# A change to a kernel

A Trainium2 kernel in raw Bass. Each change is traced through the code before it is run; then its result is given, and at the end why.

## The inputs

From the reference program:

~~~python
D_MODEL = 1024
BATCH = 1
SEQ = 256
DEPTH = 1
RET_HEADS = 4
RET_V_DIM = D_MODEL // 2 // RET_HEADS
RET_QK_DIM = RET_V_DIM // 2
RET_CHUNK = 128
ATT_HEAD_DIM = 64
ATT_HEADS = D_MODEL // 2 // ATT_HEAD_DIM
DILATED_CONFIGS = ((128, 1), (512, 4), (2048, 16))
N_EXPERTS = 16
EC_CAPACITY_FACTOR = 2
D_FF_EXPERT = 2048
RET_QK_W = RET_HEADS * RET_QK_DIM
RET_V_W = RET_HEADS * RET_V_DIM
ATT_W = ATT_HEADS * ATT_HEAD_DIM
MIX_WIDTH = RET_V_W + ATT_W
IN_PROJ_WIDTH = 2 * RET_QK_W + 2 * RET_V_W + 3 * ATT_W
RMS_EPS = 1e-6
GN_EPS = 1e-5
MASK_VALUE = -1e30
DEPTH_2 = 2
P_DIM = 256
D_FF = 2816
ML_HEADS = 4
ML_QK_DIM = 64
ML_V_DIM = 128
ML_CHUNK = 64
SW_Q_HEADS = 8
SW_KV_HEADS = 2
SW_HEAD_DIM = 64
WINDOW = 128
REL_BUCKETS = 32
REL_MAX_DIST = 128
EPS = 1e-6
ML_QK_W = ML_HEADS * ML_QK_DIM
ML_V_W = ML_HEADS * ML_V_DIM
SW_Q_W = SW_Q_HEADS * SW_HEAD_DIM
SW_KV_W = SW_KV_HEADS * SW_HEAD_DIM
_drawn_inputs = setup_inputs
def setup_inputs(seed=0):
    out = dict(first_inputs(seed))
    for name, value in second_inputs(seed + 1).items():
        if name != "x":
            out[name + "_2"] = value
    return out
def setup_inputs(seed=0):
    import zlib
    import numpy as np
    out = dict(_drawn_inputs(seed))
    spreads = {}
    factors = {'g_pre_mix': 3.146,
     'g_post_ffn': 8.0,
     'b_igate_2': 200.0,
     'ml_out_norm_2': 3.366,
     'q_norm_2': 8.0,
     'k_norm_2': 8.0,
     'sinks_2': 198.662,
     'ple_norm_2': 52.507,
     'rel_bias_2': 2.764,
     'ffn2_norm_2': 3.596}
    for name, (base, spread) in spreads.items():
        noise = np.random.default_rng([zlib.crc32(name.encode()), seed]).standard_normal(out[name].shape)
        drawn = base * np.exp(spread * noise) if base else spread * noise
        out[name] = __import__('jax').numpy.asarray(drawn.astype(out[name].dtype))
    for name, factor in factors.items():
        out[name] = (out[name] * factor).astype(out[name].dtype)
    return out
~~~

## The kernel

This version passes the check below. Parts that the changes do not touch are left out, as marked.

~~~python
import numpy as np
import concourse.bass as bass
from concourse import mybir
from contextlib import ExitStack
F32 = mybir.dt.float32
ROUNDED = mybir.dt.float32r
ALU = mybir.AluOpType
ACT = mybir.ActivationFunctionType
AX = mybir.AxisListType
P = 128
D = 1024
TOK = 256
NT = TOK // P
KT = D // P
# ... lines 15 to 17 left out
NE, CAP, FE = 16, 32, 2048
GROUP = 4
NQ = NE // GROUP
# ... lines 21 to 42 left out
FIRST_UNIT = {name: 4 * i for i, (name, _) in enumerate(IN_PIECES)}
# ... lines 44 to 51 left out
GROUP_SLOTS = GROUP * EXPERT_SLOTS
MOE_SLOTS = NE * EXPERT_SLOTS
# ... lines 54 to 75 left out
CONST_PARTS = [("ident", P), ("causal", NT * TOK), ("cap_iota", CAP), ("minus_row", ML_H * P),
# ... lines 77 to 85 left out
ONEHOT_AT = KT * NE + NQ * TOK
HN_SPLIT_AT = 6 * D + KT * NE * CAP
# ... lines 88 to 124 left out
class InOrder:
    def __init__(self, engine, program):
        self.engine, self.program, self.open = engine, program, False
# ... lines 128 to 131 left out
    def wait_ge(self, signal, value):
        self.settle()
        self.program.wait_ge(signal, value)
    def run(self, instruction, *args, **kwargs):
        self.settle()
        self.open = True
        return instruction(*args, **kwargs)
# ... lines 139 to 143 left out
def build(nc, a, const, skew, mod_rows, out):
    ctx = ExitStack()
    with ctx:
        S = Signals(nc, ctx)
# ... lines 148 to 170 left out
        spare = sb("spare", [P, 4])
# ... lines 172 to 183 left out
        onehot_rounded = nc.alloc_sbuf_tensor_at("onehot_rounded", [P, NT, NE, CAP], ROUNDED, offset=arena_at + 4 * ONEHOT_AT)
        PS = ctx.enter_context(nc.psum_tensor("PS", [P, 8, 512], F32))
# ... lines 186 to 188 left out
            def take(self, *dims):
                n = int(np.prod(dims))
                v = arena[:, self.at:self.at + n]
                self.at += n
                assert self.at <= ARENA, self.at
                if len(dims) == 2:
                    v = v.rearrange("p (a b) -> p a b", a=dims[0])
                elif len(dims) == 3:
                    v = v.rearrange("p (a b c) -> p a b c", a=dims[0], b=dims[1])
                return v
# ... lines 199 to 205 left out
        ident = con("ident")
# ... lines 207 to 237 left out
        ada_rows = [wide[:, 0, 0:512], wide[:, 0, 512:D], wide[:, 0, 0:512]]
        qkT = first.take(4, TOK)
        rv = first.take(NT, HALF)
        rg = first.take(NT, HALF)
        aqT = first.take(4, TOK)
        akT = first.take(4, TOK)
        av = first.take(NT, HALF)
        scores = first.take(4, NT * TOK)
        att_bias = early[:, 0:NT * TOK].rearrange("p (t n) -> p t n", t=NT)
        rep = early[0:SW_H, NT * TOK:NT * TOK + 3 * P]
        att_stat = first.take(3, ATT_H, NT)
        decay = arena[:, 0:RET_H * NT * TOK].rearrange("p (h n) -> p h n", h=RET_H)
        rg_tanh = rg
        rel = scores[:, 0:2, :]
# ... lines 252 to 258 stand in the diff
        xe = router.take(KT, CAP)
        aff = router.take(NT, NE)
        place = router.take(NT, NE)
        rt_stat = router.take(3, NT)
        top8 = router.take(8)
        affT = router.take(TOK)
        chosen = router.take(TOK)
        count = router.take(TOK)
        e_act = router.take(512)
        assert router.at <= 5 * D
        gate_f = mod[:, 5, :]
# ... lines 270 to 281 stand in the diff
        f_gu = ffn.take(2, TOK)
        lay = Region(0)
        gates = lay.take(8, TOK)
        gate_rows = lay.take(NT, 2 * ML_H)
        mqkT = lay.take(4, TOK)
        mva = lay.take(NT, ML_H, ML_DV + 1)
        mo = lay.take(NT, HALF)
        sq = lay.take(NT, HALF)
        sk = lay.take(NT, P)
        sv = lay.take(NT, P)
        sqT = hn[:, 0, :].rearrange("p (a n) -> p a n", a=4)
        skT = lay.take(2, TOK)
        ga = lay.take(NT, D)
        gb = lay.take(NT, D)
        sw_s = hn[:, 1, 0:6 * P].rearrange("p (a n) -> p a n", a=2)
# ... lines 297 to 311 left out
        def stage_units(off, slots, first=0, last=None):
            return range(2 * off + first, 2 * (off + slots) if last is None else 2 * off + last)
# ... lines 314 to 329 left out
        def _(sp):
# ... lines 331 to 343 left out
            def constant(name, dst, signal):
                at, n = CONST_AT[name]
                sp.dma_start(dst, const[0:dst.shape[0], at:at + n]).then_inc(S[signal], 16)
            def small_fills(name):
# ... lines 348 to 360 left out
                elif name == "av":
                    for i, gain in enumerate(("g_post_mix", "g_pre_ffn", "g_post_ffn")):
# ... lines 363 to 392 left out
            with sp.Fori(0, NQ) as q:
                for r in range(GROUP):
                    at = r * EXPERT_SLOTS
                    for part, w in enumerate(("w_gate_e", "w_up_e")):
                        rows = a[w][0, q * GROUP + r].rearrange("(p k) n -> p k n", k=KT)
                        for i in range(KT // 2):
                            big_fill(at + part * (KT // 2) + i, rows[:, 2 * i:2 * i + 2, :], q * GROUP_SLOTS)
                    rows = a["w_down_e"][0, q * GROUP + r].rearrange("(j p s) n -> p j s n", j=4, s=4)
                    for j in range(4):
                        big_fill(at + KT + j, rows[:, j, :, :], q * GROUP_SLOTS)
            for l in range(LAYERS):
                def layer_constants():
                    sp.wait_ge(S["skew_written"], 16)
                    sp.dma_start(band, bass.AP(skew.tensor, P, [[3 * P - 1, P], [3 * P * P, SW_H], [1, TOK]])).then_inc(
# ... lines 407 to 421 left out
                def ffn(pos, wi, wo, beside=None):
                    wi_l = a[wi][l].rearrange("(p k) n -> p k n", k=KT)
                    def step(i, at, before):
                        for part in range(2):
                            fill(at + part, wi_l[:, :, bass.ds(i * FFN_STEP + part * DFF, FFN_STEP)], before)
                        fill(at + 2, a[wo][l, bass.ds(i * FFN_STEP, FFN_STEP), :].rearrange(
# ... lines 428 to 431 left out
                    if beside is not None:
# ... lines 433 to 440 left out
                for j, (col, width) in enumerate(Z_PIECES):
# ... lines 442 to 449 left out
            sp.wait_ge(S["gain_full"], 16 * (LAYERS + 1))
            sp.wait_ge(S["x_layer"], NT * LAYERS + 1)
            sp.dma_start(out[0, 0:P, :], x[:, 0, :]).then_inc(S["stored"], 16)
            sp.wait_ge(S["x_half"], LAYERS)
            sp.dma_start(out[0, P:TOK, 0:512], x[:, 1, 0:512]).then_inc(S["stored"], 16)
            sp.wait_ge(S["x_layer"], NT * (LAYERS + 1))
            sp.dma_start(out[0, P:TOK, 512:D], x[:, 1, 512:D]).then_inc(S["stored"], 16)
            sp.wait_ge(S["stored"], 48)
        @block.gpsimd
        def _(pool):
            nc.gpsimd.memset(zeros[:, :], 0.0).then_inc(S["zeros"], 1)
            nc.gpsimd.memset(halves[:, :], -0.5).then_inc(S["halves"], 1)
            nc.gpsimd.memset(eps_rms[:, :], 1e-6).then_inc(S["halves"], 1)
            nc.gpsimd.memset(eps_group[:, :], 1e-5).then_inc(S["halves"], 1)
            nc.gpsimd.memset(scales[:, 0, :], 0.25).then_inc(S["halves"], 1)
# ... lines 465 to 471 stand in the diff
                n = src.shape[1]
                nc.gpsimd.tensor_tensor(src, src, eps[:, 0:n], ALU.add)
                nc.gpsimd.drain()
                nc.gpsimd.tensor_tensor(src, src, halves[:, 0:n], ALU.pow).then_inc(S[signal], 1)
            def row_root(name, l=0, src=ms[:, :]):
                inverse_root("mean_squares", norm_turn(name, l), src, eps_rms, "row_roots")
            pool.wait_ge(S["halves"], 5)
            for t in range(NT):
                row_root(f"pre{t}", 0, ms[:, t:t + 1])
            for i in range(2):
                pool.wait_ge(S["ada_row"], 2 + i)
                nc.gpsimd.dma_start(mod_rows[i].rearrange("(g n) -> g n", g=4), ada_rows[1 + i][0:P:32, :]).then_inc(
                    S["mod_written"], 16)
                pool.wait_ge(S["mod_written"], 16 * (i + 1))
# ... lines 486 to 489 left out
            for t in range(NT):
                row_root(f"post{t}", 0, ms_post[:, t:t + 1])
                row_root(f"moe{t}", 0, ms[:, t:t + 1])
# ... lines 493 to 507 left out
        def _(program):
# ... lines 509 to 514 left out
            program.dma_start(ident, const[:, 0:P]).then_inc(S["ident_full"], 16)
# ... lines 516 to 519 left out
            for i, name in enumerate(("ret_decay_fwd", "ret_decay_bwd")):
# ... lines 521 to 524 left out
            def two_banks(b):
                return PS[:, b:b + 2, :].rearrange("p b n -> p (b n)")
            def first_hi(*ns):
                for n in ns:
# ... lines 529 to 533 left out
                    activation(unit(0, n), first_part(n), ACT.Copy).then_inc(S["unit_hi"], 1)
# ... lines 535 to 540 left out
            activation(hn[:, 0, :], x[:, 0, :], ACT.Copy, scale=ms[:, 0:1]).then_inc(S["xn"], 1)
# ... lines 542 to 546 left out
            for k in range(KT):
                last = activation(hT[:, k, :], PS[:, k // 2, (k % 2) * TOK:(k % 2) * TOK + TOK], ACT.Identity,
                                  scale=scale_m[:, k:k + 1], bias=shift_m[:, k:k + 1])
                if k % 2 == 0:
                    last = activation(hT_split[:, 0, k, :], hT[:, k, :], ACT.Copy)
# ... lines 552 to 560 left out
            activation(akT.rearrange("p a n -> p (a n)"), two_banks(4), ACT.Copy).then_inc(S["cols_copied"], 1)
            act.wait_ge(S["rep"], 1)
            activation(rep, PS[0:SW_H, 6, 0:3 * P], ACT.Copy).then_inc(S["rep_copied"], 1)
            act.wait_ge(S["rep_copied"], 1)
            program.dma_start(skew.rearrange("h p n -> h p n"), rep.unsqueeze(1).to_broadcast([SW_H, P, 3 * P])).then_inc(
# ... lines 566 to 574 left out
            def att_copy(h):
# ... lines 576 to 578 left out
                activation(scores[:, 2 + h % 2, :], PS[:, 6, :], ACT.Copy).then_inc(S["att_pT"], 1)
# ... lines 580 to 588 left out
            activation(qkT.rearrange("p a n -> p (a n)"), two_banks(0), ACT.Copy).then_inc(S["cols_copied"], 1)
# ... lines 590 to 603 left out
            def y_hi(bank, k):
                activation(hT_split[:, 0, k:k + 2, :].rearrange("p k n -> p (k n)"), PS[:, bank, :], ACT.Copy).then_inc(
# ... lines 606 to 608 left out
            for turn, (bank, k) in enumerate(((0, 4), (1, 6), (4, 0), (5, 2))):
                act.wait_ge(S["first_T"], 3 + turn)
                y_hi(bank, k)
                if turn == 1:
# ... lines 613 to 615 left out
            for t in range(NT):
                act.wait_ge(S["mixed"], t + 1)
                square_sum(two_banks(2 * t), t, ms_post, unread(t))
                if t == 1:
                    act.wait_ge(S["first_T"], 7)
                    activation(hT[:, :, 0:P], two_banks(4).rearrange("p (k n) -> p k n", k=KT), ACT.Copy).then_inc(
# ... lines 622 to 624 left out
            activation(hn_split[:, 0, 0, :], hn[:, 0, :], ACT.Copy).then_inc(S["hn_hi"], 1)
            act.wait_ge(S["first_T"], 8)
            activation(hT[:, 0:4, P:TOK], PS[:, 6, :].rearrange("p (k n) -> p k n", k=4), ACT.Copy).then_inc(
                S["first_hT"], 1)
            activation(hn_split[:, 0, 1, :], hn[:, 1, :], ACT.Copy).then_inc(S["hn_hi"], 1)
            act.wait_ge(S["logits"], 1)
            act.wait_ge(S["logits_max"], 1)
            for t in range(NT):
                last = activation(aff[:, t, :], PS[:, 0, NE * t:NE * t + NE], ACT.Exp,
                                    bias=rt_stat[:, 0, t:t + 1], accum_out=rt_stat[:, 1, t:t + 1])
            last.then_inc(S["aff_exp"], 1)
            act.wait_ge(S["gathered"], 1)
            activation(group_rows[:, 0:512], PS[:, 6, :], ACT.Copy).then_inc(S["xeT"], 1)
            act.wait_ge(S["xe"], 1)
            for half in range(2):
                last = activation(xeT[:, 4 * half:4 * half + 4, 0:P], PS[:, 6 + half, :].rearrange("p (k n) -> p k n", k=4),
                                  ACT.Copy)
            last.then_inc(S["xeT"], 1)
            program.dma_start(p_("ffn1"), a["ffn1_norm_2"][0].rearrange("(p k) -> p k", k=KT)).then_inc(
                S["gain_full"], 16)
# ... lines 645 to 652 stand in the diff
                    act.wait_ge(S["big_used"], before + KT // 2)
                    activation(e_tanh, PS[:, 2, :], ACT.Tanh, scale=0.5).then_inc(S["e_tanh"], 1)
# ... lines 655 to 670 stand in the diff
                if u >= UNIT_BUFFERS or base > FIRST_UNITS:
                    act.wait_ge(S["unit_used"], base + (u - UNIT_BUFFERS + 1))
                if first_use:
                    act.wait_ge(S[f"slot{slot_pos % R}_full"], fills + 16 * (slot_pos // R + 1))
                activation(unit(0, u, *weights.shape[1:]), weights, ACT.Copy).then_inc(S["unit_hi"], 1)
            def halves_hi(us, width, base, fills):
                for u in us:
                    split_hi(u, half_slot(u, width)[0], POS_LAYER + u // 2, u % 2 == 0, base, fills)
            def gate_up_hi(off, c, base, fills):
                for part in range(2):
                    split_hi(2 * off + gate_unit(c) + part, gate_up_weights(POS_LAYER + off, c, part),
                             POS_LAYER + off + 3 * (c // 2) + part, c % 2 == 0, base, fills)
            def down_hi(off, c, base, fills):
                split_hi(2 * off + down_unit(c), down_weights(POS_LAYER + off, c),
                         POS_LAYER + off + 3 * (c // 2) + 2, c % 2 == 0, base, fills)
# ... lines 686 to 693 left out
            def norm_T_hi(name, l):
                for k in range(KT):
# ... lines 696 to 699 left out
                    activation(hT_split[:, 0, k, :], PS[:, turned_bank(name, k), (k // 4) * TOK:(k // 4) * TOK + TOK],
                               ACT.Copy, scale=1.0 if name == "mixed" else p_(name)[:, k:k + 1]).then_inc(S["hT_hi"], 1)
# ... lines 702 to 715 left out
            for l in range(LAYERS):
# ... lines 717 to 732 left out
                activation(up_first, two_banks(2), ACT.Copy).then_inc(S["up_copied"], 1)
# ... lines 734 to 737 left out
                for t in range(NT):
                    last = activation(gate_rows[:, t, :], PS[:, 4 + t, 0:2 * ML_H], ACT.Copy, scale=ms[:, t:t + 1])
                last.then_inc(S["z_copied"], 1)
                for t in range(NT):
                    last = activation(sq[:, t, 0:384], PS[:, 4 + t, 2 * ML_H:2 * ML_H + 384], ACT.Copy,
# ... lines 743 to 758 left out
                activation(sqT.rearrange("p a n -> p (a n)"), two_banks(6), ACT.Copy).then_inc(S["sqT"], 1)
# ... lines 760 to 769 left out
                def sw_copy(h):
# ... lines 771 to 773 left out
                    activation(sw_pT[:, h % 2, :], PS[:, h % 2, 0:3 * P], ACT.Copy).then_inc(S["sw_pT"], 1)
# ... lines 775 to 818 left out
                activation(a_split[:, 0, :, :].rearrange("p k n -> p (k n)"), two_banks(4), ACT.Copy).then_inc(
# ... lines 820 to 828 left out
                activation(hT_split[:, 0, 0:4, :].rearrange("p k n -> p (k n)"), two_banks(0), ACT.Copy).then_inc(
# ... lines 830 to 842 left out
                for t in range(NT):
# ... lines 844 to 850 left out
                    activation(ga[:, t, :], two_banks(4 + 2 * t), ACT.Tanh, scale=ms_scaled[:, t:t + 1]).then_inc(
                        S["ple_tanh"], 1)
        @block.vector
        def _(program):
# ... lines 855 to 859 left out
            def wide_of(v, n):
                return v.unsqueeze(len(v.shape)).to_broadcast(list(v.shape) + [n])
# ... lines 862 to 970 left out
            def y_lo(turn, bank, k):
                dve.wait_ge(S["h_rows"], KT + turn)
# ... lines 973 to 989 left out
            for t in range(NT):
# ... lines 991 to 995 left out
                dve.wait_ge(S["row_roots"], norm_turn(f"moe{t}"))
                stt(hn[:, t, :], hn[:, t, :], ms[:, t:t + 1], mod[:, 3, :], ALU.mult, ALU.add).then_inc(S["h_moe"], 1)
            def add_normed(gate, signal, apart):
                for t in range(NT):
# ... lines 1000 to 1003 left out
                    last.then_inc(S[signal], 1)
# ... lines 1005 to 1013 left out
            dve.run(V.tensor_reduce, rt_stat[:, 0, :], PS[:, 0, 0:NT * NE].rearrange("p (t e) -> p t e", t=NT), AX.X, ALU.max,
# ... lines 1015 to 1017 left out
            tt(aff, aff, wide_of(rt_stat[:, 2, :], NE), ALU.mult).then_inc(S["selected"], 1)
            dve.wait_ge(S["select_T"], 1)
            for i in range(CAP // 8):
                left = PS[0:NE, 1, 0:TOK] if i == 0 else affT[0:NE, :]
                dve.run(V.max, top8[0:NE, :], left)
                dve.run(V.match_replace, affT[0:NE, :], top8[0:NE, :], left, -1.0)
            ts(chosen[0:NE, :], affT[0:NE, :], -1.0, None, ALU.is_equal)
            dve.run(V.tensor_tensor_scan, count[0:NE, :], chosen[0:NE, :], zeros[0:NE, :], 0.0, ALU.add, ALU.add)
            tt(affT[0:NE, :], count[0:NE, :], chosen[0:NE, :], ALU.mult).then_inc(S["selected"], 1)
            dve.wait_ge(S["select_T"], 2)
            for first, last_e in ((0, GROUP), (GROUP, NE)):
                for t in range(NT):
                    last = tt(onehot_rounded[:, t, first:last_e, :],
                              con("cap_iota").unsqueeze(1).to_broadcast([P, last_e - first, CAP]),
                              wide_of(PS[:, 2, t * NE + first:t * NE + last_e], CAP), ALU.is_equal)
                last.then_inc(S["selected"], 1)
            dve.wait_ge(S["gathered"], 2)
            dve.run(V.tensor_copy, group_rows[:, 512:D], PS[:, 7, :]).then_inc(S["xeT"], 1)
            for half in range(2):
                dve.wait_ge(S["gathered"], 2 + half + 1)
                last = dve.run(V.tensor_copy, xe[:, 4 * half:4 * half + 4, :],
                               PS[:, 6 + half, :].rearrange("p (k n) -> p k n", k=4)[:, :, 0:CAP])
            last.then_inc(S["xe"], 1)
            for t in range(NT):
                last = tt(gated[:, t, :, :], onehot_rounded[:, t, :, :].bitcast(F32), wide_of(aff[:, t, :], CAP), ALU.mult)
            last.then_inc(S["selected"], 1)
            for k in range(1, KT, 2):
                dve.wait_ge(S["gathered"], 4 + k + 1)
# ... lines 1046 to 1064 stand in the diff
            add_normed(gate_f, "x_layer", 6)
            def row_of_roots(name, turn):
                dve.wait_ge(S["root_row"], turn)
                dve.run(V.tensor_copy, root_row, PS[:, ROOT_BANK[name], 0:TOK])
            def norm_T_rest(name, l, parts=range(KT)):
                for k in parts:
                    dve.wait_ge(S["hT_hi"], KT * split_turn(name, l) + (k + 1))
                    stt(hT_split[:, 1, k, :], PS[:, turned_bank(name, k), (k // 4) * TOK:(k // 4) * TOK + TOK],
                        1.0 if name == "mixed" else p_(name)[:, k:k + 1],
                        hT_split[:, 0, k, :].bitcast(F32), ALU.mult, ALU.subtract).then_inc(S["hT"], 1)
            def split_rest(u, weights, base):
                dve.wait_ge(S["unit_hi"], base + (u + 1))
                dims = weights.shape[1:]
                tt(unit(1, u, *dims), weights, unit(0, u, *dims).bitcast(F32), ALU.subtract).then_inc(
                    S["unit_split"], 1)
# ... lines 1080 to 1123 left out
            def add_rows(name, scale, signal, l, off, between=None):
                bank = 0 if name == "mixed" else 4
                for t in range(NT):
                    if t == 0:
                        dve.wait_ge(S["rows_done"], rows_turn(name, l))
                    else:
                        if between is not None:
                            between()
                        dve.wait_ge(S["unit_used"], FIRST_UNITS + l * LAYER_UNITS + 2 * off)
                    stt(x[:, t, :], PS[:, bank + 2 * t:bank + 2 * t + 2, :].rearrange("p b n -> p (b n)"), scale(t),
                        x[:, t, :], ALU.mult, ALU.add).then_inc(S[signal], 1)
            by_root = lambda t: ms_scaled[:, t:t + 1]
            for l in range(LAYERS):
# ... lines 1137 to 1160 left out
                tt(mqkT, PS[:, 6:8, :].rearrange("p b (a n) -> p (b a) n", a=2),
                   root_row.unsqueeze(1).to_broadcast([P, 4, TOK]), ALU.mult).then_inc(
# ... lines 1163 to 1172 left out
                for i, dst in enumerate((sq[:, :, 384:512], sk, sv)):
# ... lines 1174 to 1196 left out
                for u in range(2):
                    tt(kd_v[:, :, u, :], by16(sk), p_("k_gain").unsqueeze(1).to_broadcast([P, 4, DH]), ALU.mult)
                tt(by16(sq), by16(sq), p_("q_gain").unsqueeze(1).to_broadcast([P, 16, DH]),
# ... lines 1200 to 1246 left out
                for h in range(ML_H):
# ... lines 1248 to 1250 left out
                    tt(ml_w[:, h, :].rearrange("p (s n) -> p s n", s=NT), con("causal", NT),
                       m_h.unsqueeze(1).to_broadcast([P, NT, TOK]), ALU.add).then_inc(S["ml_arg"], 1)
# ... lines 1253 to 1346 left out
                for n in range(2):
                    dve.wait_ge(S["ple_up"], 2 * NT * l + 3 + n)
                    part = slice(512 * n, 512 * n + 512)
# ... lines 1350 to 1353 left out
        def _(pe):
            mm = nc.tensor.matmul
            def full(pos, fills=0):
                pe.wait_ge(S[f"slot{pos % R}_full"], fills + 16 * (pos // R + 1))
            def transpose_rows(name, src, need, l, alone=tuple(range(KT))):
                def turn(ks, t):
                    for k in ks:
                        last = nc.tensor.transpose(PS[:, turned_bank(name, k), (k // 4) * TOK + t * P:(k // 4) * TOK + (t + 1) * P],
                                                   src[:, t, k:D:KT], ident)
                    return last
                pe.wait_ge(S[need], NT * l + 1)
                turn(alone, 0)
                pe.wait_ge(S[need], NT * l + 2)
                for b in range(4):
                    turn([k for k in (b, b + 4) if k not in alone], 0) if b not in alone else None
                    turn((b, b + 4), 1).then_inc(S["turned"], 1)
            def row_of_roots(name, l):
                pe.wait_ge(S["row_roots"], norm_turn(name, l))
                for t in range(NT):
                    last = mm(PS[:, ROOT_BANK[name], t * P:(t + 1) * P], ms[:, t:t + 1].to_broadcast([P, P]), ident,
# ... lines 1374 to 1377 left out
            def ada_product(i):
                chunk, k = i // KT, i % KT
                full(POS_ADA[i])
                for g in range(4):
                    last = mm(PS[32 * g:32 * g + 32, 7, :], c_wide[:, k, :],
                              slot(POS_ADA[i], SLOT)[:, 512 * g:512 * g + 512], start=(k == 0), stop=(k == KT - 1),
                              tile_position=(0, 32 * g))
# ... lines 1385 to 1396 left out
            for k in range(KT):
                for t in range(NT):
                    last = nc.tensor.transpose(PS[:, k // 2, (k % 2) * TOK + t * P:(k % 2) * TOK + (t + 1) * P],
                                               hn[:, t, k * P:(k + 1) * P], ident)
# ... lines 1401 to 1403 left out
            nc.tensor.transpose(PS[:, 5, 0:KT], g_pre_rows, ident[0:KT, 0:KT])
            pe.wait_ge(S["ada_row"], 1)
            for j in range(4):
                last = nc.tensor.transpose(PS[:, 6, j * P:(j + 1) * P], ada_rows[0][:, j * P:(j + 1) * P], ident)
            last.then_inc(S["first_T"], 1)
            def split_mm(out, lhs, rhs, start, stop, **flags):
                passes = [mm(out, lhs[i], rhs[j], start=start and i + j == 0, stop=stop and i == 1, **flags)
# ... lines 1411 to 1419 left out
            def in_columns(name, bank, half):
                for n, kk, k, w in in_units(name, half):
# ... lines 1422 to 1425 left out
                    for part in range(4):
                        first_, last = split_mm(
                            PS[:, bank + part // 2, (part % 2) * TOK:(part % 2) * TOK + TOK],
                            [v[:, part * P:(part + 1) * P] for v in w], [hT_split[:, i, k, :] for i in range(2)],
                            start=(k == 0 and part % 2 == 0), stop=(k == KT - 1 and part % 2 == 1), skip_group_check=True)
# ... lines 1431 to 1451 left out
            mm(PS[0:SW_H, 6, 0:3 * P], relb[:, :], bucket[0:BUCKETS + 1, :], start=True, stop=True).then_inc(S["rep"], 1)
# ... lines 1453 to 1460 left out
            def att_s(h):
                lo = 64 * (h % 2)
                for t in range(NT):
                    last = mm(PS[:, 4 + h % 2, t * TOK:(t + 1) * TOK], aqT[lo:lo + 64, h // 2, t * P:(t + 1) * P],
                              akT[lo:lo + 64, h // 2, :], start=True, stop=True)
                last.then_inc(S["att_s"], 1)
            def att_turn(h):
# ... lines 1468 to 1470 left out
                for st in range(NT):
                    for t in range(NT):
                        last = nc.tensor.transpose(PS[:, 6, st * TOK + t * P:st * TOK + (t + 1) * P],
                                                   scores[:, h % 2, t * TOK + st * P:t * TOK + (st + 1) * P], ident)
                last.then_inc(S["att_t"], 1)
            def att_av(h):
                pe.wait_ge(S["att_pT"], h + 1)
                for t in range(NT):
                    for st in range(NT):
                        last = mm(PS[:, 2 + t, h * DH:(h + 1) * DH],
# ... lines 1481 to 1483 left out
            def ret_s(h):
                lo = 64 * (h % 2)
                for st in range(NT):
                    last = mm(PS[:, h % 2, st * TOK:(st + 1) * TOK], qkT[lo:lo + 64, 2 + h // 2, st * P:(st + 1) * P],
# ... lines 1488 to 1494 left out
            for h in range(ATT_H):
# ... lines 1496 to 1523 left out
                elif h == 6:
                    pe.wait_ge(S["ret_w"], RET_H)
                    for t in range(NT):
                        for g in range(RET_H):
                            for st in range(NT):
                                last = mm(PS[:, t, g * P:(g + 1) * P], decay[:, g, st * TOK + t * P:st * TOK + (t + 1) * P],
# ... lines 1530 to 1538 left out
            def y_turn(k, t, bank):
                return nc.tensor.transpose(PS[:, bank + (k % 4) // 2, (k % 2) * TOK + t * P:(k % 2) * TOK + (t + 1) * P],
                                           hn[:, t, k * P:(k + 1) * P], ident)
# ... lines 1542 to 1574 left out
            def moe_turn(t):
                pe.wait_ge(S["h_moe"], t + 1)
                for k in range(KT):
                    last = nc.tensor.transpose(PS[:, 4 + 2 * t + k // 4, (k % 4) * P:(k % 4 + 1) * P], hn[:, t, k:D:KT], ident)
                last.then_inc(S["first_T"], 1)
            def logits(t):
                pe.wait_ge(S["first_hT"], KT + 5 + 2 * t)
                for k in range(KT):
                    last = mm(PS[:, 0, t * NE:(t + 1) * NE], hT_tile(k, t), w_router[:, k, :], start=(k == 0),
# ... lines 1584 to 1591 left out
            pe.wait_ge(S["selected"], 1)
            for t in range(NT):
                last = nc.tensor.transpose(PS[0:NE, 1, t * P:(t + 1) * P], aff[:, t, :], ident)
            last.then_inc(S["select_T"], 1)
            pe.wait_ge(S["selected"], 2)
            for t in range(NT):
                last = nc.tensor.transpose(PS[:, 2, t * NE:(t + 1) * NE], affT[0:NE, t * P:(t + 1) * P],
                                           ident[0:NE, 0:NE])
            last.then_inc(S["select_T"], 1)
            pe.wait_ge(S["hn_split"], 1)
            pe.wait_ge(S["selected"], 3)
            def gather(out, k, first, last_e):
                for t in range(NT):
                    for i in range(2):
                        last = mm(out, hn_split[:, i, t, k:D:KT],
# ... lines 1607 to 1609 left out
            for half in range(2):
                for t in range(NT):
                    for i in range(2):
                        last = mm(PS[:, 6 + half, :], onehot_rounded[:, t, 0:GROUP, :].rearrange("p e c -> p (e c)"),
                                  hn_split[:, i, t, 512 * half:512 * half + 512], start=(t + i == 0), stop=(t + i == NT))
                last.then_inc(S["gathered"], 1)
            pe.wait_ge(S["xeT"], 2)
            for k in range(KT):
                last = nc.tensor.transpose(PS[:, 6 + k // 4, (k % 4) * P:(k % 4 + 1) * P], group_rows[:, k:D:KT], ident)
                if k % 4 == 3:
                    last.then_inc(S["gathered"], 1)
            def gather_rest():
                pe.wait_ge(S["selected"], 4)
                pe.wait_ge(S["xeT"], 3)
                for k in range(KT):
                    if k == 4:
# ... lines 1626 to 1642 stand in the diff
                def arrived(i):
                    pe.wait_ge(S[f"big{i % BIG}_full"], fills + 16 * (i // BIG + 1))
                for r in range(GROUP):
                    e = q * GROUP + r
                    pe.wait_ge(S["xe"], e + 1)
                    for part in range(2):
                        for i in range(KT // 2):
                            at = r * EXPERT_SLOTS + part * (KT // 2) + i
                            arrived(at)
                            for kk in range(2):
                                k = 2 * i + kk
                                for g in range(4):
                                    last = mm(PS[32 * g:32 * g + 32, 2 + part, :], xe[:, k, :],
                                              big(at, 2, SLOT)[:, kk, 512 * g:512 * g + 512],
                                              start=(k == 0), stop=(k == KT - 1), tile_position=(0, 32 * g))
# ... lines 1658 to 1663 stand in the diff
                        if s == 0:
# ... lines 1665 to 1672 stand in the diff
                        for s in range(4):
                            for g in range(4):
                                last = mm(PS[32 * g:32 * g + 32, 5, 0:256], e_hT[:, s, 32 * j:32 * j + 32],
                                          big(at, 4, D)[:, s, 256 * g:256 * g + 256],
# ... lines 1677 to 1694 stand in the diff
                    passes = [mm(out, lhs[i], rhs[j], start=start and i + j == 0, stop=stop and i == 1, **flags)
                              for i, j in ((0, 0), (0, 1), (1, 0))]
                    return passes[0], passes[-1]
                def take(u):
                    pe.wait_ge(S["unit_split"], FIRST_UNITS + l * LAYER_UNITS + (u + 1))
                def halves_product(us, first_k, n_k, width, outs, turn=None, by_bank=1):
                    per_unit = half_slot(0, width)[1] // width
                    for n, u in enumerate(us):
                        take(u)
                        for kk in range(per_unit):
                            k = first_k + n * per_unit + kk
                            if turn is not None:
                                pe.wait_ge(S["hT"], KT * turn + (k + 1))
                            w = [unit(i, u, per_unit, width)[:, kk, :] for i in range(2)]
                            for m, (out_, lhs, rhs) in enumerate(outs(w, k)):
                                flags = {} if by_bank == 1 else {"skip_group_check": True}
# ... lines 1711 to 1718 left out
                def rows_split(off, n_k, banks, k_at=0, turn=None, last_k=None):
                    halves_product(stage_units(off, n_k // 2, 0, last_k), 0, n_k, D, lambda w, k: [
                        (PS[:, banks + 2 * t + n, :], hT_rows(k_at + k, t), columns(w, 512 * n, 512 * n + 512))
                        for t in range(NT) for n in range(2)], turn)
                def tile_rows(us, ks, t, n_k, bank, lhs, turn=None):
                    for k, u in zip(ks, us):
                        if t == 0:
                            take(u)
                            if turn is not None:
                                pe.wait_ge(S["hT"], KT * turn + (k + 1))
# ... lines 1729 to 1737 left out
                def rows_by_tile(off, turn, bank):
                    rows_split(off, KT, bank, turn=turn, last_k=4)
                    us = stage_units(off, 4, 4, KT)
                    tile_rows(us, range(4, KT), 0, KT, bank, hT_rows, turn).then_inc(S["rows_done"], 1)
                    tile_rows(us, range(4, KT), 1, KT, bank + 2, hT_rows)
                def ffn(off, hidden, base, turn, name):
                    def first_up(base, turn):
                        pe.wait_ge(S["unit_split"], base + 2 * off + 2)
                        for k in range(KT):
                            pe.wait_ge(S["hT"], KT * turn + (k + 1))
                            for part in range(2):
                                _, last = split_mm(PS[:, 0, part * TOK:(part + 1) * TOK],
                                                   [unit(i, 2 * off + part, KT, P)[:, k, :] for i in range(2)],
                                                   [hT_split[:, i, k, :] for i in range(2)],
                                                   start=(k + part == 0), stop=(k == KT - 1), skip_group_check=True)
                                if k == KT - 1:
                                    last.then_inc(S["unit_used"], 1)
                    def up(c, base):
                        for part in range(2):
                            n = 2 * off + gate_unit(c) + part
                            pe.wait_ge(S["unit_split"], base + (n + 1))
                            for k in range(KT):
# ... lines 1760 to 1764 left out
                                else:
                                    bank = 2 * (c % 2) + part
                                    first = mm(PS[:, bank, :].rearrange("p (i n) -> p i n", i=2), w[0], hT_split[:, :, k, :],
                                               start=(k == 0), stop=False, skip_group_check=True)
                                    last = mm(PS[:, bank, 0:TOK], w[1], hT_split[:, 0, k, :], start=False,
                                              stop=(k == KT - 1), skip_group_check=True)
# ... lines 1771 to 1773 left out
                    def down(c, hidden, base):
# ... lines 1775 to 1777 left out
                        for t in range(NT):
                            for half in range(2):
                                first, last = split_mm(
# ... lines 1781 to 1783 left out
                                    start=False, stop=False, skip_group_check=True)
# ... lines 1785 to 1789 left out
                    first_up(base, turn)
                    row_of_roots(name, l)
                    for b in range(4):
                        mm(PS[:, 4 + b, 0:2], zeros[0:1, 0:P], zeros[0:1, 0:2], start=True, stop=False,
                           skip_group_check=True)
# ... lines 1795 to 1805 left out
                transpose_rows("ffn1", x, "x_layer", l, alone=(0, 4, 1, 5))
                ffn(OFF_FFN1, l * 2 * FFN_SUBS, FIRST_UNITS + l * LAYER_UNITS, turned_turn("ffn1", l), "ffn1")
                def ple_up(t, n, bank):
                    for j in range(2):
                        last = mm(PS[:, bank, :], pT[:, j, t * P:(t + 1) * P],
# ... lines 1811 to 1816 left out
                def piece(j, outs, first=0, last=4, turn=None, by_bank=1):
                    halves_product(stage_units(OFF_Z + 2 * j, 2, first, last), 2 * first, KT, Z_PIECES[j][1], outs,
                                   turn, by_bank)
# ... lines 1820 to 1822 left out
                piece(0, lambda w, k: [(PS[:, 6 + part // 2, (part % 2) * TOK:(part % 2 + 1) * TOK],
                                        columns(w, part * P, (part + 1) * P), hT_cols(k))
                                       for part in range(4)], turn=turned_turn("mix", l), by_bank=2)
# ... lines 1826 to 1830 left out
                for g in range(2):
                    for t in range(NT):
                        last = nc.tensor.transpose(PS[0:ML_H, 6 + g, t * P:(t + 1) * P],
                                                   gate_rows[:, t, ML_H * g:ML_H * g + ML_H], ident)
# ... lines 1835 to 1842 left out
                for j in range(4):
                    for t in range(NT):
                        last = nc.tensor.transpose(PS[:, 6 + j // 2, (j % 2) * TOK + t * P:(j % 2) * TOK + (t + 1) * P],
                                                   sq[:, t, j * P:(j + 1) * P], ident)
# ... lines 1847 to 1849 left out
                for g in range(SW_KV):
                    for t in range(NT):
                        last = nc.tensor.transpose(PS[:, 1, g * TOK + t * P:g * TOK + (t + 1) * P],
                                                   kd[:, t, g * P:(g + 1) * P], ident)
                last.then_inc(S["heads_T"], 1)
                for which, at in ((7, 0), (2, 8)):
                    for t in range(NT):
                        last = nc.tensor.transpose(PS[:, 0, at + ML_H * t:at + ML_H * t + ML_H],
                                                   gates[0:ML_H, which, t * P:(t + 1) * P], ident[0:ML_H, 0:ML_H])
                last.then_inc(S["heads_T"], 1)
                def sw_s_(pair):
# ... lines 1861 to 1863 left out
                    for rows, keys, at in ((slice(P, TOK), slice(0, TOK), 0), (slice(0, P), slice(0, P), TOK)):
                        for odd in range(2):
                            lo = 64 * odd
                            last = mm(PS[:, odd, at:at + keys.stop], sqT[lo:lo + 64, pair, rows], skT[lo:lo + 64, g, keys],
# ... lines 1868 to 1870 left out
                def sw_turn(pair):
                    for h in (2 * pair, 2 * pair + 1):
                        pe.wait_ge(S["sw_p"], l * SW_H + h + 1)
                        for at in (0, P, TOK):
                            last = nc.tensor.transpose(PS[:, h % 2, at:at + P], sw_s[:, h % 2, at:at + P], ident)
                        last.then_inc(S["sw_t"], 1)
                def sw_av(h):
# ... lines 1878 to 1880 left out
                    mm(PS[:, 6, h * DH:(h + 1) * DH], sw_pT[:, h % 2, TOK:3 * P], v(0), start=True, stop=True)
                    mm(PS[:, 7, h * DH:(h + 1) * DH], sw_pT[:, h % 2, 0:P], v(0), start=True, stop=False)
                    mm(PS[:, 7, h * DH:(h + 1) * DH], sw_pT[:, h % 2, P:TOK], v(1), start=False, stop=True).then_inc(
# ... lines 1884 to 1888 left out
                def neg_m(pair):
                    pe.wait_ge(S["mo"], l + 1)
                    for h in (2 * pair, 2 * pair + 1):
                        last = mm(PS[:, 4 + h // 2, (h % 2) * TOK:(h % 2) * TOK + TOK],
# ... lines 1893 to 1895 left out
                def ml_s(pair):
# ... lines 1897 to 1900 left out
                    for h in (2 * pair, 2 * pair + 1):
                        lo = 64 * (h % 2)
                        for st in range(NT):
                            last = mm(PS[:, 4 + h % 2, st * TOK:(st + 1) * TOK],
# ... lines 1905 to 1907 left out
                def ml_av(pair):
# ... lines 1909 to 1911 left out
                    for h in (2 * pair, 2 * pair + 1):
                        for t in range(NT):
                            for st in range(t + 1):
                                last = mm(PS[:, 4 + t, (h % 2) * (ML_DV + 1):(h % 2 + 1) * (ML_DV + 1)],
# ... lines 1916 to 1918 left out
                def branch_T(src, lo, bank):
                    for k in range(4):
                        for t in range(NT):
                            last = nc.tensor.transpose(
                                PS[:, bank + k // 2, (k % 2) * TOK + t * P:(k % 2) * TOK + (t + 1) * P],
                                src[:, t, lo + k:lo + HALF:4], ident)
# ... lines 1925 to 1986 left out
def shape_constants():
    c = {name: np.zeros((P, n), np.float32) for name, n in CONST_PARTS}
    c["ident"][:] = np.eye(P)
# ... lines 1990 to 2000 left out
    c["cap_iota"][:] = 1 + np.arange(CAP)
# ... lines 2002 to 2028 left out
~~~

## The check

Each version is built for the chip and then run in the instruction-level simulator with its race detector on. The run must end, and the outputs must be finite and agree with the reference within bounds. A version can fail by a data race, a semaphore race, a deadlock, NaN or inf, wrong values, a read of memory that it has not written, or a refusal by the build. The simulator fills memory that was never written with NaN and refuses most reads of bytes that still belong to an earlier tile. The race detector takes semaphore waits and drains, with what follows from them, as order. Queue order serves between TensorE's matmuls and transposes, except in the row-tile case below; on another engine it does not order a compute instruction's write after an earlier compute instruction's read, whatever the distance. It also counts as data races, when nothing orders them, two engines on one PSUM bank and 32-partition quadrant, reads included; two matmuls from different row tiles of one tiling mode into one bank and quadrant; and two Pool instructions in which different Q7 cores both read or both write the same 16 partitions, the cores being counted from each operand's start partition. A wait on an engine's compute instruction covers its earlier compute instructions. Most reads of SBUF or PSUM bytes last written under another tensor's name are refused, padding included.

## Change 1, to the kernel above

~~~diff
--- before.py
+++ after.py
@@ -252,7 +252,9 @@
         ln_count, dist = cur[:, 0:NT * TOK], p_rows.rearrange("p t n -> p (t n)")
         router = Region(0)
         w_router = router.take(KT, NE)
-        GT = router.take(NQ, TOK)
+        e_hT = router.take(4, P)
+        gated_e = router.take(NT, 4 * CAP)
+        GT_e = router.take(TOK)
         assert router.at == ONEHOT_AT
         onehot = router.take(NT, NE * CAP).rearrange("p t (e c) -> p t e c", e=NE)
         gated = router.take(NT, NE * CAP).rearrange("p t (e c) -> p t e c", e=NE)
@@ -270,12 +272,10 @@
         e_tanh = onehot[:, 0, :, :].rearrange("p e c -> p (e c)")
         e_hid = onehot[:, 1, :, :].rearrange("p e c -> p (e c)")
         group_rows = gated.rearrange("p t e c -> p (t e c)")
-        e_hT = gated[:, 0, :, :].rearrange("p e c -> p (e c)").rearrange("p (s n) -> p s n", s=4)
         moe = Region(6 * D)
         xeT = moe.take(KT, NE * CAP)
         assert moe.at == HN_SPLIT_AT
-        Y = moe.take(D)
-        GT_group = moe.take(TOK)
+        Y_e = moe.take(TOK)
         ffn = Region(0)
         f_tanh = ffn.take(2, TOK)
         f_act = ffn.take(2, TOK)
@@ -465,7 +465,6 @@
             nc.gpsimd.memset(scales[:, 1, :], 0.5).then_inc(S["halves"], 1)
             nc.gpsimd.memset(relb[:, :], MASKED).then_inc(S["relb_masked"], 1)
             nc.gpsimd.memset(spare[:, 0:1], 0.0).then_inc(S["xe_free"], 1)
-            nc.gpsimd.memset(spare[:, 1:2], 0.0).then_inc(S["combined"], 1)
             nc.gpsimd.memset(spare[:, 2:3], 0.0).then_inc(S["big_used"], BIG)
             def inverse_root(need, turn, src, eps, signal):
                 pool.wait_ge(S[need], turn)
@@ -645,8 +644,7 @@
             for k in range(0, KT, 2):
                 act.wait_ge(S["gathered"], 4 + k + 1)
                 activation(xeT[:, k, P:NE * CAP], PS[:, LATE_BANK[k % 4], 0:NE * CAP - P], ACT.Copy).then_inc(S["xeT"], 1)
-            act.wait_ge(S["gathered"], 4 + KT + 1)
-            activation(GT.rearrange("p q n -> p (q n)"), two_banks(0), ACT.Copy).then_inc(S["GT"], 1)
+            act.wait_ge(S["gathered"], 4 + KT)
             def hidden_rows(q):
                 for r in range(GROUP):
                     before = BIG + q * GROUP_SLOTS + r * EXPERT_SLOTS
@@ -655,16 +653,11 @@
                     act.wait_ge(S["e_tr"], q * GROUP + r + 1)
                     activation(e_hT.rearrange("p s n -> p (s n)"), PS[:, 4, :], ACT.Copy).then_inc(S["e_hT"], 1)
                     act.wait_ge(S["big_used"], before + EXPERT_SLOTS)
-                    if r == 0:
-                        act.wait_ge(S["combined"], q + 1)
-                    for g in range(4):
-                        last = activation(Y[32 * r:32 * r + 32, 256 * g:256 * g + 256],
-                                          PS[32 * g:32 * g + 32, 5, 0:256], ACT.Copy)
-                    last.then_inc(S["y_copied"], 1)
+                    activation(Y_e, PS[:, 5, 0:TOK], ACT.Copy).then_inc(S["y_copied"], 1)
             hidden_rows(0)
             for q in act.loop(NQ, 1):
                 hidden_rows(q)
-            for t, (signal, turn) in enumerate((("combined_first", NQ), ("combined", 1 + NQ))):
+            for t, (signal, turn) in enumerate((("combined_first", 1), ("combined", 1))):
                 act.wait_ge(S[signal], turn)
                 square_sum(two_banks(6 * t), t, ms_post, arena[:, 6 * D:7 * D])
             def split_hi(u, weights, slot_pos, first_use, base, fills):
@@ -1046,19 +1039,19 @@
                 dve.run(V.tensor_copy, xeT[:, k, P:NE * CAP], PS[:, LATE_BANK[k % 4], 0:NE * CAP - P]).then_inc(S["xeT"], 1)
             dve.wait_ge(S["xeT"], 3 + KT)
             def hidden_rows(q):
-                dve.wait_ge(S["combined"], q + 1)
-                dve.run(V.tensor_copy, GT_group, GT[:, bass.ds(q, 1), :].rearrange("p q n -> p (q n)")).then_inc(
-                    S["GT_group"], 1)
                 for r in range(GROUP):
                     e = q * GROUP + r
                     if r > 0 or not isinstance(q, int):
                         dve.wait_ge(S["xe_free"], e + 1)
                         dve.run(V.tensor_copy, xe, xeT[:, :, bass.ds(e * CAP, CAP)]).then_inc(S["xe"], 1)
+                    dve.run(V.tensor_copy, gated_e.rearrange("p t (g c) -> p t g c", g=4),
+                            gated[:, :, bass.ds(e, 1), :].to_broadcast([P, NT, 4, CAP])).then_inc(S["GT"], 1)
                     dve.wait_ge(S["e_tanh"], e + 1)
                     stt(e_act, e_tanh, 1.0, PS[:, 2, :], ALU.add, ALU.mult)
                     dve.wait_ge(S["big_used"], BIG + q * GROUP_SLOTS + r * EXPERT_SLOTS + KT)
                     stt(e_hid, e_act, 0.5, PS[:, 3, :], ALU.mult, ALU.mult).then_inc(S["e_hid"], 1)
-            dve.wait_ge(S["GT"], 1)
+                    dve.wait_ge(S["gathered"], 4 + KT + 2 * e + 1)
+                    dve.run(V.tensor_copy, GT_e, PS[:, 5, TOK:2 * TOK]).then_inc(S["GT_group"], 1)
             hidden_rows(0)
             for q in dve.loop(NQ, 1):
                 hidden_rows(q)
@@ -1626,17 +1619,24 @@
                         pe.wait_ge(S["xeT"], 3 + 4)
                     gather(PS[:, LATE_BANK[k % 4], 0:NE * CAP - P], k, GROUP, NE).then_inc(S["gathered"], 1)
                 pe.wait_ge(S["xeT"], 3 + KT)
-                pe.wait_ge(S["selected"], 5)
-                for q in range(NQ):
-                    for t in range(NT):
-                        last = nc.tensor.transpose(
-                            PS[:, q // 2, (q % 2) * TOK + t * P:(q % 2) * TOK + (t + 1) * P],
-                            gated[:, t, GROUP * q:GROUP * q + GROUP, :].rearrange("p e c -> p (e c)"), ident)
-                last.then_inc(S["gathered"], 1)
-            def open_sums():
-                pe.wait_ge(S["GT"], 1)
                 for bank in LATE_BANK:
                     mm(PS[:, bank, 0:2], zeros[0:1, 0:P], zeros[0:1, 0:2], start=True, stop=False, skip_group_check=True)
+            def combine(e, signals=(None, None)):
+                pe.wait_ge(S["GT_group"], e + 1)
+                pe.wait_ge(S["y_copied"], e + 1)
+                for turn in range(2):
+                    if turn == 1:
+                        last.then_inc(S["gathered"], 1)
+                        pe.wait_ge(S["gathered"], 4 + KT + 2 * e + 2)
+                    for t in range(NT):
+                        for n in range(2):
+                            g = 2 * n + (t + turn) % 2
+                            rows = slice(32 * g, 32 * g + 32)
+                            last = mm(PS[:, 6 * t + n, TOK * (g % 2):TOK * (g % 2) + TOK], GT_e[rows, t * P:(t + 1) * P],
+                                      Y_e[rows, :], start=False, stop=False, skip_group_check=True,
+                                      tile_position=(32 * g, 0))
+                        if turn == 1 and signals[t] is not None:
+                            last.then_inc(S[signals[t]], 1)
             def experts(q):
                 fills = q * (GROUP_SLOTS // BIG * 16)
                 alone = isinstance(q, int)
@@ -1658,6 +1658,12 @@
                             last.then_inc(S["big_used"], 1)
                     if alone and r == 0:
                         gather_rest()
+                    else:
+                        combine(e - 1)
+                    pe.wait_ge(S["GT"], e + 1)
+                    for t in range(NT):
+                        last = nc.tensor.transpose(PS[:, 5, TOK + t * P:TOK + (t + 1) * P], gated_e[:, t, :], ident)
+                    last.then_inc(S["gathered"], 1)
                     pe.wait_ge(S["e_hid"], e + 1)
                     for s in range(4):
                         last = nc.tensor.transpose(PS[:, 4, s * P:(s + 1) * P], e_hid[:, s:512:4], ident)
@@ -1665,8 +1671,7 @@
                             last.then_inc(S["xe_free"], 1)
                     last.then_inc(S["e_tr"], 1)
                     pe.wait_ge(S["e_hT"], e + 1)
-                    if r > 0:
-                        pe.wait_ge(S["y_copied"], e)
+                    pe.wait_ge(S["GT_group"], e + 1)
                     for j in range(4):
                         at = r * EXPERT_SLOTS + KT + j
                         arrived(at)
@@ -1677,18 +1682,10 @@
                                           start=(j == 0 and s == 0), stop=(j == 3 and s == 3),
                                           tile_position=(0, 32 * g))
                         last.then_inc(S["big_used"], 1)
-                    if alone and r == 0:
-                        open_sums()
-                pe.wait_ge(S["GT_group"], q + 1)
-                pe.wait_ge(S["y_copied"], (q + 1) * GROUP)
-                for t in range(NT):
-                    for n in range(2):
-                        last = mm(PS[:, 6 * t + n, :], GT_group[:, t * P:(t + 1) * P], Y[:, 512 * n:512 * n + 512],
-                                  start=False, stop=False, skip_group_check=True)
-                    last.then_inc(S["combined" if t == 1 else "combined_first"], 1)
             experts(0)
             with pe.Fori(1, NQ) as q:
                 experts(q)
+            combine(NE - 1, ("combined_first", "combined"))
             for l in range(LAYERS):
                 layer_fills = l * (LAYER_SLOTS // R * 16)
                 def split_mm(out, lhs, rhs, start, stop, **flags):
~~~

### Trace

1. Hunks in the diff's order.
   - Router region: `GT` (1024 columns) goes; `e_hT` (512), `gated_e` (256) and `GT_e` (256) come in.
   - `e_hT` leaves `gated[:, 0]`. `Y` and `GT_group` give way to `Y_e` (256) at `HN_SPLIT_AT`.
   - Pool: the memset that seeded `combined` is removed.
   - ACT: waits `gathered` 4+KT, drops the GT copy, copies bank 5 into `Y_e` in one instruction, and waits 1 on `combined_first` and `combined`.
   - DVE: per expert it builds `gated_e` (signal `GT`), then copies bank 5 columns 256:512 into `GT_e` (signal `GT_group`).
   - PE: the sums open in `gather_rest`; `combine(e)` uses row tiles into banks 0, 1, 6, 7; gate transposes go into bank 5; the waits before the down product change; a final `combine(NE - 1)` is added.

2. Space. `w_router` 128 + 512 + 256 + 256 = 1152, and `ONEHOT_AT` = 8·16 + 4·256 = 1152, so the assert holds. `xeT` ends at 6144 + 4096 = 10240 = `HN_SPLIT_AT`. `Y_e` takes 256 columns where `Y` took 1024. All new views are `arena` views, written and read under that name.

3. Mapping. Down products leave partition 32g+c, column n of bank 5 equal to output column 256g+n of capacity slot c. `Y_e` copies this unchanged. `gated_e` repeats the 32 gates of e four times, so after the transpose `GT_e[32g+c, t*P+token]` is the gate for every g. In `combine`, g = 2n + (t+turn)%2 goes to bank 6t+n, columns 256·(g%2), which is model column 512n + 256(g%2) = 256g. Over two turns each (t, g) occurs once: t=0 gives g=0,2 then 1,3; t=1 gives g=1,3 then 0,2. The values agree.

4. Do row tiles collide in a bank? Turn 0 puts tile 0 in bank 0, tile 2 in bank 1, tile 1 in bank 6 and tile 3 in bank 7. Turn 1 swaps in tiles 1, 3, 0, 2. Between the turns stand `last.then_inc(S["gathered"], 1)` and a wait for 4+KT+2e+2, which covers turn 0's earlier matmuls. From turn 1 of e to turn 0 of e+1, the path is: down products of e+1 increment `big_used`, ACT waits on it, `y_copied` rises, PE waits `y_copied` e+2. That orders tile 1 before tile 0 in bank 0. The opening matmul on row 0 and tile 1 in bank 6 at e=0 are ordered by the same path.

5. `gathered` counts. There are 4 first increments and 8 late gathers, so 12. Expert 0's transpose makes 13, and DVE waits 12+0+1 = 13. Expert 1 runs `combine(0)`: 14, waited as 14; its transpose makes 15, waited as 15. Expert 7: `combine(6)` gives 12+12+2 = 26, transpose 27 = 12+14+1. The end: expert 15's transpose gives 43 and `combine(15)` gives 44 = 12+30+2. Only PE increments it, in program order, so no other increment can meet a wait.

6. Does ACT's shorter wait expose `onehot`? `e_tanh` overwrites `onehot[:, 0]`, which PE's late gathers and DVE's `gated` product read. `gathered` 12 covers all eight gathers. PE's k=4 gather waits `xeT` 3+4; only the k=0..3 copies can supply the last four, and DVE's copies of k=1 and 3 follow its `gated` product. The DVE read is therefore ordered too, although the wait on `selected` 5 is gone. PE never reads `gated` directly now; it reads `gated_e` after `GT`.

7. Does `gated` survive? `e_hT` no longer lies on it, and `group_rows` was consumed before `gated` was written (DVE waits `gathered` 4). `e_tanh` and `e_hid` lie on `onehot`. Later experts read intact gates.

8. Accumulation bits. The opening matmul has `start=True` and M=128, so it clears each whole bank over four quadrants and sets columns 0:2 to zero with bits set. The PSUM page of the Trainium skill says that a matmul without the flag overwrites where the bit is clear and adds where it is set. Columns 256:512 are overwritten at expert 0 and added to later. Opening follows `xeT` 3+KT, so both copying engines have left those banks. Nothing writes them before `combine(0)`.

9. Bank 5 conflicts. Transposes for e write 256:512; DVE reads after `gathered`; PE waits `GT_group` e+1 before the down product writes 0:256 of the same bank. ACT reads after `big_used`. PE's next transpose into bank 5 follows `combine(e)`, which waits `y_copied` e+1. The down product's `start` clears bits only after GT was copied. DVE's next read follows that same PE transpose, so ACT and DVE never overlap there.

10. Buffer reuse.
   - `gated_e`: DVE rewrites it after waiting for the previous transpose's `gathered`.
   - `GT_e`: rewritten after a transpose issued behind `combine(e-1)`, and the wait covers those matmuls.
   - `Y_e`: rewritten after down products that follow `combine(e-1)`; at e=0 the `hn_split` reads are covered by `gathered` 12.
   - `e_hT`: rewritten after `e_tr`, which is behind the previous down product.

11. Deadlock on a middle expert, e=5. DVE copies `xe` after `xe_free` 6 and builds `gated_e`. PE does gate and up, then `combine(4)`, whose `GT_group` 5 and `y_copied` 5 come from work already fed. PE takes `GT` 6 and transposes. ACT needs only `big_used` for tanh; DVE gives `e_hid`, meets the transpose count and gives `GT_group` 6; PE goes on to the down product. No cycle appears. At e=0, ACT needs `gathered` 12 and DVE needs `xeT` 11, both supplied within `gather_rest`.

12. Legality. Operands start at 0/32/64/96 with matching `(32g, 0)`; K=32, M=128, N=256 is half a bank. The tensor engine page of the Trainium skill allows those row positions. The `gated_e` copy has a partition dim and three free dims with a zero step on the source; its dynamic index resembles the one for `xeT`. The same-engine read of `gated` passes through `dve.run`, which settles first; the body of `settle` is left out.

13. End. `combined_first` rises on turn 1's t=0 matmul, when banks 0 and 1 have both turns; `combined` rises after banks 6 and 7. With the seed removed both reach 1, as ACT waits. No other printed line waits on `combined`; omitted ones cannot be judged.

14. Weighing: no fault follows from the printed lines. The riskiest new access is two row tiles sharing one sum bank, closed between turns by the wait on `gathered` 4+KT+2e+2 and between experts by `y_copied`. The forecast is that the version passes, with some doubt left for the builder's view of the row tiles.

Verdict before the run: it passes the check (chance of passing: 86 in 100).

### Result

The version passed the check.

## Why change 1 passed

A near version failed with a data race:

~~~text
PsumBankConflict: PSUM bank conflict (core 0): PE WRITE(PS) and the earlier PE WRITE(PS) both use PSUM bank 0, partitions 0-31, and nothing orders them: the earlier instruction is PE instruction #1053 and engine PE is only synchronized with PE instructions through #988. PSUM collision: two Tensor Engine matmuls from different row tiles (stationary operands at SBUF partitions 0 and 32, tiling mode 32x128) write the same PSUM bank quadrant (partitions 0-127 and 0-127) without ordering. The PE array runs different row tiles of one tiling mode concurrently; on trn2 this is NRT error 1004 (PSUM_COLLISION) at 4 or more fp32 columns per matmul and silently wrong sums at 1-2 columns.
[cut]
~~~

From that version to this one:

~~~diff
--- before.py
+++ after.py
@@ -1051,5 +1051,5 @@
                     dve.wait_ge(S["big_used"], BIG + q * GROUP_SLOTS + r * EXPERT_SLOTS + KT)
                     stt(e_hid, e_act, 0.5, PS[:, 3, :], ALU.mult, ALU.mult).then_inc(S["e_hid"], 1)
-                    dve.wait_ge(S["gathered"], 4 + KT + e + 1)
+                    dve.wait_ge(S["gathered"], 4 + KT + 2 * e + 1)
                     dve.run(V.tensor_copy, GT_e, PS[:, 5, TOK:2 * TOK]).then_inc(S["GT_group"], 1)
             hidden_rows(0)
@@ -1626,4 +1626,7 @@
                 pe.wait_ge(S["y_copied"], e + 1)
                 for turn in range(2):
+                    if turn == 1:
+                        last.then_inc(S["gathered"], 1)
+                        pe.wait_ge(S["gathered"], 4 + KT + 2 * e + 2)
                     for t in range(NT):
                         for n in range(2):
~~~

The easiest place to break was inside `combine(e)`. Turn 0 writes banks 0, 1, 6 and 7 with stationary operands at partitions 0, 64, 32 and 96. Turn 1 returns to the same banks with 32, 96, 0 and 64. Both turns cover all four quadrants, and TensorE issue order does not order different row tiles of one tiling mode. That rule is in the check's text, the message and the Trainium skill's PSUM page.

The lines that hold it are `last.then_inc(S["gathered"], 1)` and `pe.wait_ge(S["gathered"], 4 + KT + 2 * e + 2)`. The wait on turn 0's last matmul covers its earlier ones.

The near version lacked them. Its message names bank 0 and partitions 0 and 32, which match turn 0 (g=0) and turn 1 (g=1), likely of one `combine`. PE was synchronized only through #988, while the earlier write was #1053. The second increment per expert is why DVE's count became `4 + KT + 2 * e + 1`.

Between experts, `pe.wait_ge(S["y_copied"], e + 1)` orders the tiles. ACT's copy has waited on `big_used` from down products that PE issued after the previous `combine`. The same path orders the opening matmuls before `combine(0)`.

The trace in hindsight. The forecast was right. Step 4 decided it: it lists the tiles per bank in both turns and finds the wait between them, the very lines the near version lacked. Recounted: expert 0's transpose brings `gathered` to 13, `combine(6)` to 26, expert 7's transpose to 27, and the last two increments to 43 and 44. Step 12 leaned on the omitted body of `settle`, and step 13 on omitted lines for other waits on `combined`. The pass settles both doubts for the checker, as well as the builder's acceptance of the row tiles. No chip run is shown.

To carry over. When a change splits a matmul into row tiles that return to a PSUM bank, list tile and bank per turn and find a completion wait or an explicit drain between different tiles of one tiling mode in one bank and quadrant. If that wait adds an increment to a shared semaphore, recount every other wait on it.
